# A change to a kernel

A Trainium2 kernel in raw Bass. Each change is traced through the code before it is run; then its result is given, and at the end why.

## The inputs

From the reference program:

~~~python
D_MODEL = 1024
BATCH = 1
SEQ = 512
DEPTH = 1
SSD_HEADS = 8
SSD_HEAD_DIM = 64
SSD_D = SSD_HEADS * SSD_HEAD_DIM
SSD_GROUPS = 2
SSD_STATE = 128
SSD_CONV = 4
SSD_CHUNK = 128
SSD_CONV_DIM = SSD_D + 2 * SSD_GROUPS * SSD_STATE
SSD_COLS = SSD_D + SSD_CONV_DIM + SSD_HEADS
RWKV_HEADS = 8
RWKV_HEAD_DIM = 64
RWKV_D = RWKV_HEADS * RWKV_HEAD_DIM
DECAY_LORA = 64
AAA_LORA = 64
GATE_LORA = 128
RWKV_COLS = 3 * RWKV_D + DECAY_LORA + AAA_LORA + GATE_LORA
RWKV_GN_EPS = 64e-5
D_MIX = SSD_D + RWKV_D
D_IN = SSD_COLS + RWKV_COLS
D_FF = 2816
FFN_CONV = 3
NORM_EPS = 1e-6
D_BRANCH = 512
N_BRANCHES = 3
EPS = 1e-6
GMLP_CHUNK = 128
GMLP_GROUPS = 4
GMLP_GDIM = D_BRANCH // GMLP_GROUPS
GLA_HEADS = 4
GLA_DK = D_BRANCH // 2 // GLA_HEADS
GLA_DV = D_BRANCH // GLA_HEADS
GLA_GATE_RANK = 16
GLA_GATE_TAU = 16.0
GLA_CHUNK = 64
DSA_HEADS = 4
DSA_HDIM = D_BRANCH // DSA_HEADS
DSA_IDX_HEADS = 4
DSA_IDX_DIM = 64
DSA_QBLOCK = 128
DSA_TOPK_MAX = 256
N_BUCKETS = 32
N_GROUPS = 4
def setup_inputs(seed=0):
    out = dict(first_inputs(seed))
    for name, value in second_inputs(seed + 1).items():
        if name != "x":
            out[name + "_2"] = value
    return out
def setup_inputs(seed=0):
    import zlib
    import numpy as np
    out = dict(_drawn_inputs(seed))
    spreads = {}
    factors = {'ssd_conv_b': 2.832,
     'rwkv_w2': 8.0,
     'rwkv_a0': 3.484,
     'rwkv_k_k': 3.451,
     'rwkv_ln_w': 3.072,
     'rwkv_ln_b': 6.892,
     'ffn_conv_b': 3.131,
     'b_mod_2': 4.463,
     'g_norm1_2': 3.131,
     'g_norm2_2': 3.572,
     'gmlp_ln_g_2': 8.0,
     'gmlp_ln_b_2': 27.74,
     'gmlp_b_s_2': 7.537,
     'gla_w_gate2_2': 4.394,
     'gla_b_gate_2': 8.0,
     'gla_norm_g_2': 8.0,
     'dsa_qnorm_g_2': 8.0,
     'dsa_knorm_g_2': 8.0,
     'rel_bias_2': 7.124,
     'b_branch_gate_2': 8.0,
     'b_group_2': 33.08,
     'b_router_2': 37.333}
    for name, (base, spread) in spreads.items():
        noise = np.random.default_rng([zlib.crc32(name.encode()), seed]).standard_normal(out[name].shape)
        drawn = base * np.exp(spread * noise) if base else spread * noise
        out[name] = __import__('jax').numpy.asarray(drawn.astype(out[name].dtype))
    for name, factor in factors.items():
        out[name] = (out[name] * factor).astype(out[name].dtype)
    return out
~~~

## The kernel

This version passes the check below. Parts that the changes do not touch are left out, as marked.

~~~python
from contextlib import ExitStack
import numpy as np
import concourse.bass as bass
from concourse import mybir
F32 = mybir.dt.float32
F32R = mybir.dt.float32r
I32 = mybir.dt.int32
ALU = mybir.AluOpType
ACT = mybir.ActivationFunctionType
AX = mybir.AxisListType
T = 512
P = 128
NT = T // P
D = 1024
KT = D // P
UNIT = 2048
CHUNK = UNIT // 2
RING = 2
PADW = 516
# ... lines 20 to 27 left out
CH = 64
# ... lines 29 to 36 left out
XS, BM, CM, DT, WA, GL, RR, KK_, VV, ZZ, N_PROJ = 0, 4, 6, 8, 9, 10, 11, 15, 19, 23, 28
# ... lines 38 to 48 left out
SMALL, N_SMALL = layout(
# ... lines 50 to 60 left out
def build(nc, units, fixed, x, skew, out):
    ctx = ExitStack()
    with ctx:
        ring = ctx.enter_context(nc.sbuf_tensor("weight_ring", [P, RING, UNIT], F32))
# ... lines 65 to 70 left out
        tiny = ctx.enter_context(nc.sbuf_tensor("tiny", [P, 1024], F32))
# ... lines 72 to 76 left out
        def sem(name):
            if name not in sems:
                sems[name] = ctx.enter_context(nc.semaphore(name))
            return sems[name]
        def C(name, rows=P, a=0, b=None):
            o, w = CONSTS[name]
            return fix[0:rows, C0 + o + a:C0 + o + (w if b is None else b)]
        def S(name, j=0, n=1, rows=P):
            o, _ = SMALL[name]
            return fix[0:rows, S0 + o + j:S0 + o + j + n]
        def M(name, r0=0, r1=P, a=0, b=None):
            o, w = MATS[name]
            return fix[r0:r1, M0 + o + a:M0 + o + (w if b is None else b)]
        def A(off, n=T, r0=0, r1=P):
            assert off + n <= n_arena, (off, n, n_arena)
            return arena[r0:r1, off:off + n]
# ... lines 93 to 97 left out
        free = [sem(f"bank{b}_free") for b in range(8)]
        used = [0] * 8
        place = {}
        def bank_of(what, k=0):
            return place[what, k][0]
        def filled(eng, what, k=0, it=None):
            b, n, per = place[what, k]
            eng.wait_ge(full[b], n + 1 if it is None else it * per + (n + 1))
        def emptied(eng, what, k=0, it=None):
            b, n, per = place[what, k]
            eng.wait_ge(free[b], n + 1 if it is None else it * per + (n + 1))
        def freed(what, k=0):
            return free[place[what, k][0]]
        class Chain:
            def __init__(self, eng, name):
                self.eng, self.sem, self.n, self.it, self.per = eng, sem(name), 0, None, 0
            def link(self, ins):
                self.n += 1
                ins.then_inc(self.sem, 1)
                self.eng.wait_ge(self.sem, self.n if self.it is None else self.it * self.per + self.n)
# ... lines 118 to 123 left out
        def part(name, off, cols, base=None):
            return nc.alloc_sbuf_tensor_at(name, [P, cols], F32R, offset=(arena_at if base is None else base) + 4 * off)
        class Weights:
            def __init__(self, name, off):
                self.hi, self.lo = part(name + "_hi", off, 2 * CHUNK), part(name + "_lo", off + 2 * CHUNK, 2 * CHUNK)
            def slot(self, q):
                c = slice(q % 2 * CHUNK, (q % 2 + 1) * CHUNK)
                return self.hi[:, c], self.lo[:, c]
        class Tiles:
            def __init__(self, name, n, lo_off, hi=None, hi_off=None):
                self.off = lo_off
                self.his = hi if hi is not None else part(name + "_hi", hi_off, n * T)
                self.los = part(name + "_lo", lo_off, n * T)
            def raw(self, k):
                return A(self.off + k * T)
            def hi(self, k):
                return self.his[:, k * T:(k + 1) * T]
            def lo(self, k):
                return self.los[:, k * T:(k + 1) * T]
        x_hi = part("normed_hi", 0, KT * T, xn_at)
        PROJ = 0
        YM = N_PROJ * PADW
        WK = YM + 8 * T
        def proj(t, r0=0, r1=P, shift=0):
            return A(PROJ + t * PADW + 3 - shift, T, r0, r1)
# ... lines 149 to 160 stand in the diff
            return A(WK + i * T, T, r0, r1)
        e_AT, e_BH, e_KH, e_BP, e_KP = range(5)
        pr_KK, pr_W, pr_P, pr_INV, pr_B = [A(WK + 8704 + i * T) for i in range(5)]
        def tm(i):
            return A(WK + 2560 + i * T).rearrange("p (t c) -> p t c", t=NT)
        t_A, t_BP, t_KP, t_V = range(4)
        TM_ORDER = ((t_A, t_BP, t_KP, t_V), (t_A, t_V, t_BP, t_KP))
        r_X, r_Z, r_LV, r_AT = [A(WK + 6656 + i * T) for i in range(4)]
# ... lines 169 to 181 left out
        def rows_of(i):
            return slice(i * CH, (i + 1) * CH)
# ... lines 184 to 186 left out
        SG = PROJ + ZZ * PADW
        mod_rows = proj(ZZ + 4)[:, 0:256]
        mod_rows2 = [[A(at_ + 256 * j, 256) for j in range(2)] for at_ in (28800, 17920)]
        MOD_COLS = 256
# ... lines 191 to 194 left out
        class Pair:
            def __init__(self, sub):
                self.hi, self.lo = (lambda i: acts.hi(2 * sub + i)), (lambda i: acts.lo(2 * sub + i))
# ... lines 198 to 250 left out
        v_rs = tiny[:, T:2 * T]
# ... lines 252 to 258 left out
        dec3 = small(96)
        expA = small(1)
        x_sums, x_rs = dec3[:, 0:NT], dec3[:, NT:2 * NT]
# ... lines 262 to 266 left out
        sel4 = small(1)
        c_last = small(32)
        mod = small(48)
# ... lines 270 to 276 stand in the diff
        rsum = small(4)
        rinv = small(4)
        rt_l = small(80)
        rt_w = [small(16) for _ in range(5)]
        rt_s = [small(4) for _ in range(8)]
# ... lines 282 to 293 left out
        slot, gid_m, gid, gid_f = late(4).bitcast(I32), late(9), late(3), late(9)
# ... lines 295 to 298 left out
        PSB = [ps[:, b, :] for b in range(8)]
        @block.tensor
        def _(pe):
            chunk = [0]
            def mm(o, l, r, start=True, stop=True):
                return nc.tensor.matmul(o, l, r, start=start, stop=stop)
            def tr(o, i):
                k = i.shape[0]
                return nc.tensor.transpose(o, i, C("ident", k, 0, k))
            def open_(what, k, b, it=None, per=0):
                if used[b]:
                    pe.wait_ge(free[b], used[b] if it is None else it * per + used[b])
                place[what, k] = (b, used[b], per)
                used[b] += 1
                return PSB[b]
            def close(last, what, k=0):
                last.then_inc(full[place[what, k][0]], 1)
            def take(weights, it=None, per=0):
                q = chunk[0]
                chunk[0] += 1
                pe.wait_ge(sem("split_ready"), q + 1 if it is None else it * per + (q + 1))
                return weights.slot(q)
            def norm_sum(what, srcs, ones, ready, b=4):
                o = open_(what, 0, b)
                for k, src in enumerate(srcs):
                    pe.wait_ge(*ready(k))
                    last = mm(o, ones, src, k == 0, k == len(srcs) - 1)
                close(last, what)
            n_rs = [0]
            def token_sums(what, srcs, ready, b=4):
                o = open_(what, 0, b)
                for k, src in enumerate(srcs):
                    pe.wait_ge(*ready(k))
# ... lines 332 to 335 left out
            def spread_rs(what, b=4):
                n_rs[0] += 1
                pe.wait_ge(sem("rstd_ready"), n_rs[0])
# ... lines 339 to 342 left out
            def tile_of(w, nk, width, col, rhs, o, first, ready=None):
                hi, lo = [part_.rearrange("p (k c) -> p k c", k=nk) for part_ in w]
                c = slice(col, col + P)
                for k in range(nk):
                    if ready:
                        pe.wait_ge(sem(ready), k + 1)
                    begun = mm(o, hi[:, k, c], rhs.hi(k), k == 0, False)
                    if first and k == 0:
# ... lines 351 to 356 stand in the diff
                    w = take(weights)
                    o = open_(what, t0, b0 + t0 % nb)
                    close(tile_of(w, KT, P, 0, rhs, o, True, None if i else ready), what, t0)
                    t0 += 1
            def modulation(i):
                if i:
# ... lines 363 to 366 left out
                    if i == N_MOD1:
                        last.then_inc(sem("mod_ready"), 1)
                        return
                rows_of_unit(i, W_MOD_UNIT + i, 7)
            def rows_of_unit(i, u, b):
                pe.wait_ge(sem(f"weights{u % RING}_loaded"), 16 * (u // RING + 1))
# ... lines 373 to 399 left out
            pe.wait_ge(sem("rstd_ready"), n_rs[0])
# ... lines 401 to 409 left out
            for i in range(3):
                for t in range(NT):
                    last = tr(o[:, (i * NT + t) * 8:(i * NT + t + 1) * 8], ym([0, 5, 2][i], 0, 8)[:, t * P:(t + 1) * P])
                    if i == 0 and t == 0:
                        last.then_inc(sem("split_used"), 1)
# ... lines 415 to 421 left out
            def prepare(m, step, b):
# ... lines 423 to 434 left out
                if step == 4:
                    norm_sum(f"sum_bonus{m}", [pr_INV], C("blk64"), lambda _: (sem("bonus_in"), m + 1), b)
# ... lines 437 to 517 left out
            for m in range(4):
# ... lines 519 to 629 left out
                for t in range(NT):
                    for e in range(2):
                        for step in range(2):
                            for i in range(2):
                                q, b = rows_of(i), 4 * e + t
                                if step == 0:
                                    mm(c8(o)[q, b, :], c8(r_AWW)[q, b, :], c8(r_RB)[q, b, :], True, False)
                                else:
                                    last = mm(c8(o)[q, b, :], tm(t_V)[q, t, rows_of(e)], c8(r_RK)[q, b, :], False, True)
                close(last, "ry_w", m)
# ... lines 640 to 645 stand in the diff
                o = open_(("s", cn), 0, 0)
                q = rows_of(cn % 2)
# ... lines 648 to 653 stand in the diff
                norm_sum(f"sum_y{m}", [ew(m)], C("blk64"),
                         lambda _: (freed(("rwkv_y", 1), m), place[("rwkv_y", 1), m][1] + 1), 4 + m % 2)
            for m in range(4):
                if m == 0:
                    for j in range(4):
                        emptied(pe, "ry_r", j)
                        emptied(pe, "ry_w", j)
                o = [open_(("rwkv_y", i), m, 2 * (m % 2) + i) for i in range(2)]
                for t in range(NT):
                    for i in range(2):
                        q, cn = rows_of(i), 2 * t + i
                        for e in range(2):
                            b = 4 * e + t
                            last = mm(c8(o[i])[rows_of(e), t, :], C("ident")[q, q], c8(proj(KK_ + m))[q, b, :], True, cn == 0)
                            if cn:
                                last = mm(c8(o[i])[rows_of(e), t, :], h_all[q, (cn - 1) // 2, 2 * m + e, :],
                                          c8(proj(RR + m))[q, b, :], False, True)
                        if t == NT - 1:
# ... lines 672 to 701 stand in the diff
            sums("sum_post_mix", sq8, "sq_post_mix")
            spread_rs("sum_post_mix")
            last_rows(0, 0)
# ... lines 705 to 707 left out
            def up(kind, phase, sub, it=None, ready=None):
# ... lines 709 to 1000 left out
            def expert_up(s):
# ... lines 1002 to 1005 left out
                hi, lo = [w[s % 3].rearrange("p (u h k c) -> p u h k c", u=2, h=2, k=KT) for w in (e_hi, e_lo)]
# ... lines 1007 to 1042 left out
        def _(act):
            n_rstd = [0]
            def f(o, i, func, **kw):
                return nc.scalar.activation(o, i, func, **kw)
            def rstd():
                n_rstd[0] += 1
                act.wait_ge(sem("variance_inverted"), n_rstd[0])
                f(v_rs[:, 0:P], v_tmp[:, 0:P], ACT.Sqrt).then_inc(sem("rstd_ready"), 1)
# ... lines 1051 to 1072 left out
            def evac(what, k, o, i=None, func=ACT.Copy, **kw):
                filled(act, what, k)
                f(o, PSB[bank_of(what, k)] if i is None else i, func, **kw).then_inc(freed(what, k), 1)
# ... lines 1076 to 1083 left out
            f(x_rs, x_rs, ACT.Sqrt).then_inc(sem("rstd_ready"), 1)
# ... lines 1085 to 1096 left out
            for t in range(N_PROJ - 1):
# ... lines 1098 to 1101 left out
                if t == 18:
                    f(expA[:, :], S("a_log"), ACT.Exp).then_inc(sem("exp_a_ready"), 1)
                    act.wait_ge(sem("dt_abs_ready"), 1)
                    f(ym(4, 0, 8), ym(3, 0, 8), ACT.Exp, scale=-1.0).then_inc(sem("dt_exp_ready"), 1)
                if t == 20:
                    act.wait_ge(sem("to_end_ready"), 1)
                    f(ym(3, 0, 8), ym(3, 0, 8), ACT.Exp).then_inc(sem("to_end_exp_ready"), 1)
            act.wait_ge(sem("mixed"), 2)
            f(A(TW, T, 0, CH), proj(WA, 0, CH), ACT.Tanh).then_inc(sem("tanh_ready"), 1)
            f(proj(GL), proj(GL), ACT.Sigmoid).then_inc(sem("sigmoid_ready"), 1)
            def prepare(m, step):
                if step == 1:
                    if m == 0:
                        act.wait_ge(sem("mixed"), 14)
                    f(pr_P, proj(KK_ + m), ACT.Square, scale=S("k_k", m)).then_inc(sem("sq_kk"), 1)
                    f(pr_KK, proj(KK_ + m), ACT.Copy, scale=S("k_k", m)).then_inc(sem("kk_scaled"), 1)
                    evac("a_low", m, pr_B, None, ACT.Sigmoid, bias=S("a0", m))
                    emptied(act, "a_low", m)
                    f(pr_INV, pr_B, ACT.Identity, scale=S("k_a", m), bias=one_ka[:, m:m + 1]).then_inc(sem("ka_ready"), 1)
                if step == 2:
                    evac("w_low", m, pr_W, None, ACT.Sigmoid, bias=S("w0", m))
                if step == 4:
                    act.wait_ge(sem("kk_inverted"), m + 1)
                    f(kk_rs, kk_rs, ACT.Sqrt).then_inc(sem("kk_rs_ready"), 1)
# ... lines 1126 to 1158 left out
            def ssd_gate_rows():
                act.wait_ge(sem("gated_ready"), 1)
                act.wait_ge(sem("sigmoid_ready"), 1)
                f(A(SG), proj(GL), ACT.Copy).then_inc(sem("sg_ready"), 1)
            for m in range(4):
# ... lines 1164 to 1180 left out
                evac("aww", m, r_AWW)
                evac("hh", m, h_all[:, :, 2 * m:2 * m + 2, :].rearrange("p t e i -> p e t i"),
                     PSB[bank_of("hh", m)].rearrange("p (e t i) -> p e t i", e=2, t=NT))
# ... lines 1184 to 1197 stand in the diff
            last_mod_row(0, 0)
            squares_of_x(lambda k: A(SQ1 + k * T), "sq_pre_ffn")
            rstd()
            round_hi(in_ff, "sum_pre_ffn")
            last_mod_row(0, 1)
            def silu_gates(j, phase, sub, it=None):
                for i in range(4):
# ... lines 1205 to 1208 left out
                    f(A(F_UB + i * PADW + 3), PSB[i], ACT.Copy).then_inc(freed("ffn_up", k), 1)
# ... lines 1210 to 1221 left out
            for k in range(KT):
                emptied(act, "ffn_down", ("last", 0, k))
                f(A(F_CMB + k * T), A(F_ACC + k * T), ACT.Square).then_inc(sem("sq_post_ffn"), 1)
# ... lines 1225 to 1233 left out
            act.wait_ge(sem("mod_added"), 1)
# ... lines 1235 to 1253 left out
            f(sq_qk, p2(DQ), ACT.Square).then_inc(sem("sq_qk"), 1)
            for lv in range(1, 8):
# ... lines 1256 to 1263 left out
                f(sq_qk, p2(DQ + lv), ACT.Square).then_inc(sem("sq_qk"), 1)
# ... lines 1265 to 1276 left out
            f(row_rs[1], row_rs[1], ACT.Sqrt).then_inc(sem("row_rs_ready"), 1)
            for hh in range(4):
                filled(act, "gla_o", hh)
                f(sq_gla[hh], PSB[bank_of("gla_o", hh)], ACT.Square).then_inc(sem("sq_gla"), 1)
# ... lines 1281 to 1283 left out
            f(row_rs[0], row_rs[0], ACT.Sqrt).then_inc(sem("row_rs_ready"), 1)
# ... lines 1285 to 1297 left out
            def gate(n, m):
                b = len(sig[n])
                if m >= b:
                    if n == 0:
                        emptied(act, ("branch", 0), m - b)
                    else:
                        act.wait_ge(sem("merged"), (n - 1) * KT + m - b + 1)
                if n == 0 and m == 3:
                    act.wait_ge(sem("relu_used"), 12)
                evac(("gates", n), m, sig[n][m % b], None, ACT.Sigmoid, bias=S("b_branch", n * KT + m))
# ... lines 1308 to 1362 left out
            def expert_hi(s, u):
                if s < NX:
                    c = slice(u * UNIT, (u + 1) * UNIT)
                    act.wait_ge(sem(f"expert{s % 3}_{u}_loaded"), 16 * (s // 3 + 1))
                    f(e_hi[s % 3][:, c], e_raw[s % 3][:, c], ACT.Copy).then_inc(sem("expert_hi"), 1)
            def rows_hi(b):
                for i in range(2):
                    c = slice(i * T, (i + 1) * T)
                    emptied(act, "rows", 2 * b + i)
                    f(xt_hi[xt_of(b)][:, c], xt_raw[xt_of(b)][:, c], ACT.Copy).then_inc(sem("rows_hi"), 1)
# ... lines 1373 to 1386 left out
        def _(dve):
            ch = Chain(dve, "vector_step")
# ... lines 1389 to 1391 left out
            def tt(o, a, b, op):
                return V.tensor_tensor(o, a, b, op)
            def ts(o, a, s1, s2=None, op0=ALU.mult, op1=None):
                return V.tensor_scalar(o, a, s1, s2, op0) if op1 is None else V.tensor_scalar(o, a, s1, s2, op0, op1)
            def stt(o, a, s1, b, op0, op1):
                return V.scalar_tensor_tensor(o, a, s1, b, op0, op1)
            def invert_variance(what, scale, add, op1=ALU.add, k=0):
                n_rstd[0] += 1
                filled(dve, what, k)
                V.tensor_scalar(v_tmp[:, 0:P], PSB[bank_of(what, k)][:, 0:P], scale, add, ALU.mult, op1).then_inc(freed(what, k), 1)
                emptied(dve, what, k)
                V.reciprocal(v_tmp[:, 0:P], v_tmp[:, 0:P]).then_inc(sem("variance_inverted"), 1)
            def rstd(what, scale, add, op1=ALU.add, k=0):
                invert_variance(what, scale, add, op1, k)
                filled(dve, ("rs", what))
                return PSB[bank_of(("rs", what))]
            n_hi = [0]
            def scaled_parts(tiles, what, rs, gain, ready, shift=None, source=None):
                for k in range(KT + 2):
                    if k < KT:
                        if source:
                            emptied(dve, source, k)
                        stt(tiles.raw(k), res[:, k, :], gain(k), rs, ALU.mult, ALU.mult)\
                            .then_inc(sem("scaled") if k < KT - 1 else freed(("rs", what)), 1)
                    if k >= 2:
                        j = k - 2
                        dve.wait_ge(sem("hi_rounded"), n_hi[0] + j + 1)
                        raw, hi = tiles.raw(j), tiles.hi(j).bitcast(F32)
                        if shift is None:
                            tt(tiles.lo(j), raw, hi, ALU.subtract).then_inc(sem(ready), 1)
                        else:
                            stt(tiles.lo(j), raw, shift(j), hi, ALU.add, ALU.subtract).then_inc(sem(ready), 1)
                n_hi[0] += KT
            def split(tiles, k, ready):
                link(V.tensor_copy(tiles.hi(k), tiles.raw(k)))
                tt(tiles.lo(k), tiles.raw(k), tiles.hi(k).bitcast(F32), ALU.subtract).then_inc(sem(ready), 1)
# ... lines 1428 to 1439 left out
            V.reciprocal(x_rs, x_rs).then_inc(sem("variance_inverted"), 1)
            dve.wait_ge(sem("params_loaded"), 16)
            filled(dve, ("rs", "sum_pre_mix"))
            scaled_parts(in1, "sum_pre_mix", PSB[bank_of(("rs", "sum_pre_mix"))], lambda k: S("g_pre_mix", k), "xn_ready",
                         source="x")
            pv = A(PROJ, N_PROJ * PADW).rearrange("p (t c) -> p t c", c=PADW)
            V.memset(pv[:, :, 0:3], 0.0).then_inc(sem("pads_zeroed"), 1)
            dve.wait_ge(sem("fixed_loaded"), 32)
            for name, o in [("strict64", k_strict), ("incl64", k_incl), ("level0t", k_level0t), ("ident", k_ident)] + \
# ... lines 1449 to 1454 stand in the diff
                buf = A(CONV + (t % 2) * T)
                link(ts(buf, proj(t), S("conv_w", 3 * 8 + t), S("conv_b", t), ALU.mult, ALU.add))
                link(stt(buf, proj(t, shift=1), S("conv_w", 2 * 8 + t), buf, ALU.mult, ALU.add))
                link(stt(buf, proj(t, shift=2), S("conv_w", 1 * 8 + t), buf, ALU.mult, ALU.add))
                link(stt(buf, proj(t, shift=3), S("conv_w", t), buf, ALU.mult, ALU.add))
                V.tensor_copy(proj(t), buf).then_inc(sem("conv_ready"), 1)
            dt, cs, de, t3, t4, t5, t6, t7 = [ym(i, 0, 8) for i in (0, 5, 2, 3, 4, 1, 6, 7)]
# ... lines 1462 to 1465 left out
            for i, t in enumerate([WA, GL] + list(range(RR, RR + 12))):
# ... lines 1467 to 1469 left out
                stt(proj(t), buf, S("mu", i), proj(t), ALU.mult, ALU.add).then_inc(sem("mixed"), 1)
                if i == 5:
# ... lines 1472 to 1478 left out
                    tt(four(t3), last, four(cs), ALU.subtract).then_inc(sem("to_end_ready"), 1)
# ... lines 1480 to 1482 left out
            def prepare(m, step):
                kt, rt, vt = proj(KK_ + m), proj(RR + m), proj(VV + m)
                if step == 2:
                    dve.wait_ge(sem("ka_ready"), m + 1)
                    link(tt(kt, kt, pr_INV, ALU.mult))
                    stt(pr_INV, rt, S("r_k", m), kt, ALU.mult, ALU.mult).then_inc(sem("bonus_in"), 1)
                if step == 3:
                    filled(dve, "kk_sums", m)
                    ts(kk_rs, PSB[bank_of("kk_sums", m)][:, 0:8], 1e-24, None, ALU.max).then_inc(freed("kk_sums", m), 1)
                    emptied(dve, "kk_sums", m)
                    V.reciprocal(kk_rs, kk_rs).then_inc(sem("kk_inverted"), 1)
                if step == 7 or m and step == 3:
                    emptied(dve, "w_low", m)
                    V.tensor_tensor_scan(pr_P, C("carry64"), pr_W, 0.0, ALU.mult, ALU.add).then_inc(sem("log_sums_ready"), 1)
                if step == 4:
                    filled(dve, f"sum_bonus{m}")
                    tt(ym(4 + m), vt, PSB[bank_of(f"sum_bonus{m}")], ALU.mult).then_inc(freed(f"sum_bonus{m}"), 1)
# ... lines 1500 to 1509 left out
            V.tensor_copy(dec3[:, :], PSB[bank_of("dec3")][:, 0:96]).then_inc(freed("dec3"), 1)
# ... lines 1511 to 1557 left out
            def gated(m):
                emptied(dve, "proj", ZZ + m)
                emptied(dve, "ssd_y", m)
                if m < 3:
                    link(tt(ym(m), ym(m), proj(ZZ + m), ALU.mult))
                else:
                    tt(ym(m), ym(m), proj(ZZ + m), ALU.mult).then_inc(sem("gated_ready"), 1)
                    dve.wait_ge(sem("gated_ready"), 1)
                tt(proj(XS + m), ym(m), ym(m), ALU.mult).then_inc(sem("sq_ssd"), 1)
            def ssd_norm(g):
                rs = PSB[bank_of(("rs", f"sum_ssd{g}"))]
# ... lines 1569 to 1576 stand in the diff
                dve.wait_ge(sem("pair_decay_ready"), h + 1)
                tt(xn[:, h, :], proj(CM + h // 4), xn[:, h, :], ALU.mult)
                tt(A(s_HB + (h % 4) * T), A(s_HB + (h % 4) * T), A(s_GT + (h // 4) * T), ALU.mult)\
                    .then_inc(sem("mt_ready"), 1)
# ... lines 1581 to 1591 left out
            def begin_pair(m):
# ... lines 1593 to 1600 left out
                tt(ew(e_BH), pr_B, pr_INV, ALU.mult).then_inc(sem("pair_begun"), 1)
# ... lines 1602 to 1605 left out
                tt(ct(ew(e_KP)), ct(ew(e_KH)), last, ALU.mult).then_inc(sem("pair_ready"), 1)
# ... lines 1607 to 1613 left out
            for m in range(4):
# ... lines 1615 to 1633 left out
                for lv in range(1, 6):
# ... lines 1635 to 1644 left out
                        if lv < 5:
                            tt(x, x, PSB[bank_of((f"XU{lv}", m), e)][:, 0:256], ALU.add)\
                                .then_inc(freed((f"XU{lv}", m), e), 1)
                    if m == 0 and lv == 1:
# ... lines 1649 to 1654 stand in the diff
                v4 = lambda a: a.rearrange("p (e t) i -> p e t i", e=2)
                link(tt(o, v4(rep8(k_ident)), v4(pls.unsqueeze(2).to_broadcast([P, 8, CH])), ALU.mult))
                if m < 3:
                    prepare(m + 1, 6)
                    begin_pair(m + 1)
# ... lines 1660 to 1675 stand in the diff
            link(V.tensor_copy(ids, ids_i))
            for m in range(4):
                for i in range(2):
# ... lines 1679 to 1699 stand in the diff
            n_add = [0]
            def add_normed(src, gain, what, rs):
                for k in range(KT + 1):
                    if k < KT:
                        stt(src(k), src(k), S(gain, k), rs, ALU.mult, ALU.mult)\
                            .then_inc(sem("term_ready") if k < KT - 1 else freed(("rs", what)), 1)
# ... lines 1706 to 1719 left out
            rs = rstd("sum_post_mix", 1.0 / D, 1e-6)
            add_normed(n_, "g_post_mix", "sum_post_mix", rs)
            def last_mod(g):
                c = slice(40 + 4 * g, 44 + 4 * g)
                filled(dve, "mod_columns", g)
                tt(mod[:, c], PSB[7][:, 0:4], S("b_mod", 40 + 4 * g, 4), ALU.add).then_inc(freed("mod_columns", g), 1)
            rs = rstd("sum_pre_ffn", 1.0 / D, 1e-6)
            scaled_parts(in_ff, "sum_pre_ffn", rs, lambda k: S("g_pre_ffn", k), "ffn_in_ready")
            def conv_gate(j, phase, sub, it=None):
# ... lines 1729 to 1734 left out
                for i in range(4):
# ... lines 1736 to 1739 left out
                    stt(c, u(2), tap(i, 0), c, ALU.mult, ALU.add).then_inc(sem("ffn_taps_used"), 1)
# ... lines 1741 to 1770 left out
            rs = rstd("sum_post_ffn", 1.0 / D, 1e-6)
            add_normed(acc, "g_post_ffn", "sum_post_ffn", rs)
            link(stt(gmod[:, :], mod[:, 8:8 + KT], 1.0, S("g1", 0, KT), ALU.add, ALU.mult))
            rs = rstd("sum_1", 1.0 / D, 1e-6)
# ... lines 1775 to 1778 left out
            for m in range(2):
                filled(dve, "forget", m)
                ts(bt[m], PSB[bank_of("forget", m)], S("b_gate", m), None, ALU.add).then_inc(freed("forget", m), 1)
# ... lines 1782 to 1803 left out
            rs = rstd("gmlp_var", 1.0 / T, 1e-6)
# ... lines 1805 to 2079 left out
            def scale_of(b):
                dve.wait_ge(sem(f"rows{b % 3}_loaded"), 16 * (b // 3 + 1))
                ts(x_scale[b % 2], C("ident"), xb[b % 3][:, D + 5:D + 6]).then_inc(sem("scale_ready"), 1)
# ... lines 2083 to 2134 left out
        def _(pool):
            ch = Chain(pool, "pool_step")
            unit, chunk = [0], [0]
            def unit_loaded(u, it=None, per=0):
                v = 16 * (u // RING + 1)
                pool.wait_ge(sem(f"weights{u % RING}_loaded"), v if it is None else it * (16 * per // RING) + v)
            def split_unit(weights, i, it=None, halves=2):
                u, q = unit[0] + i, chunk[0] + 2 * i
                unit_loaded(u, it, 2)
                for c in range(halves):
                    if i:
                        pool.wait_ge(sem("split_used"), q + c if it is None else it * 4 + (q + c))
                    raw = ring[:, u % RING, c * CHUNK:(c + 1) * CHUNK]
                    hi, lo = weights.slot(q + c)
# ... lines 2149 to 2152 left out
                    nc.gpsimd.tensor_tensor(lo, raw, hi.bitcast(F32), ALU.subtract).then_inc(sem("split_ready"), 1)
            def split_units(weights, n, between=0, last=2):
                split_unit(weights, 0)
                unit[0] += between
                times = (n - 1) // 2
                with pool.Fori(0, times) as it:
                    ch.enter(it, 4)
                    split_unit(weights, 1, it)
                    split_unit(weights, 2, it)
                ch.leave(times)
                if n % 2 == 0:
                    split_unit(weights, n - 1, None, last)
                unit[0] += n
                chunk[0] += 2 * n
            nc.gpsimd.iota(ids_i[:, 0:4], [[P, 4]], base=0, channel_multiplier=0).then_inc(sem("ids_ready"), 1)
            nc.gpsimd.iota(ids_i[:, 4:7], [[1, 3]], base=0, channel_multiplier=0).then_inc(sem("ids_ready"), 1)
            nc.gpsimd.iota(ids_i[:, 7:11], [[-1, 4]], base=4, channel_multiplier=0).then_inc(sem("ids_ready"), 1)
            split_units(w_in1, 14, last=1)
# ... lines 2171 to 2178 stand in the diff
            split_units(w_in2, 18, 2)
            filled(pool, "p2", 35)
            split_units(w_br[0], 2 * 6)
            filled(pool, "dsa_y", 3)
            split_units(w_br[2], 6 + 4)
# ... lines 2184 to 2200 left out
        def _(sp):
            for t in range(NT):
                sp.dma_start(A(XT + t * D, D), x[t * P:(t + 1) * P, :]).then_inc(sem(f"x{t}_loaded"), 16)
            for u in range(RING):
                sp.dma_start(ring[:, u, :], units[u, :, :]).then_inc(sem(f"weights{u}_loaded"), 16)
# ... lines 2206 to 2218 left out
            def load_unit(u):
# ... lines 2220 to 2222 left out
                else:
                    sp.wait_ge(sem("split_ready"), halves_split(before))
                sp.dma_start(ring[:, u % RING, :], units[place_of(u), :, :]).then_inc(sem(f"weights{u % RING}_loaded"), 16)
            def stream(first, end):
                times = (end - first) // RING
                with sp.Fori(0, times) as i:
                    for j in range(RING):
                        u = first + j
                        sp.wait_ge(sem("split_ready"), i * (2 * RING) + halves_split(u - RING))
                        sp.dma_start(ring[:, u % RING, :],
                                     units[bass.ds(RING * i + place_of(u), 1), :, :].rearrange("a p n -> (a p) n"))\
                            .then_inc(sem(f"weights{u % RING}_loaded"), 16)
# ... lines 2235 to 2301 left out
def _rwkv_tiles(a):
    r, w, k, v, lo, g = np.split(a, np.cumsum([512, 64, 512, 512, 64]), axis=-1)
# ... lines 2304 to 2373 left out
    for k, (_, n) in SMALL.items():
# ... lines 2375 to 2395 left out
~~~

## The check

Each version is built for the chip and then run in the instruction-level simulator with its race detector on. The run must end, and the outputs must be finite and agree with the reference within bounds. A version can fail by a data race, a semaphore race, a deadlock, NaN or inf, wrong values, a read of memory that it has not written, or a refusal by the build. The simulator fills memory that was never written with NaN and refuses most reads of bytes that still belong to an earlier tile. The race detector takes semaphore waits and drains, with what follows from them, as order. Queue order serves between TensorE's matmuls and transposes, except in the row-tile case below; on another engine it does not order a compute instruction's write after an earlier compute instruction's read, whatever the distance. It also counts as data races, when nothing orders them, two engines on one PSUM bank and 32-partition quadrant, reads included; two matmuls from different row tiles of one tiling mode into one bank and quadrant; and two Pool instructions in which different Q7 cores both read or both write the same 16 partitions, the cores being counted from each operand's start partition. A wait on an engine's compute instruction covers its earlier compute instructions. Most reads of SBUF or PSUM bytes last written under another tensor's name are refused, padding included.

## Change 1, to the kernel above

~~~diff
--- before.py
+++ after.py
@@ -149,12 +149,24 @@
         def ym(t, r0=0, r1=P):
             return A(YM + t * T, T, r0, r1)
         XT = PROJ
-        SQ1 = 8208
+        SQ1 = WK
         in1 = Tiles("in1", KT, WK, x_hi)
         w_in1 = Weights("w_in1", WK + 4096)
         CONV = WK + 8192
-        y1 = Tiles("y1", KT, YM, None, WK + 6144)
-        w_out1 = Weights("w_out1", WK + 2048)
+        class MixIn(Tiles):
+            def hi(self, k):
+                s = (0, 5, 6, 7, 1, 2, 3, 4)[k]
+                return self.his[:, s * T:(s + 1) * T]
+        class Triple:
+            def __init__(self, name, offs):
+                self.parts = [[part(f"{name}{i}_{n}", o, CHUNK) for n, o in zip(("hi", "lo"), pair)]
+                              for i, pair in enumerate(offs)]
+            def slot(self, q):
+                hi, lo = self.parts[q % 3]
+                return hi[:, :], lo[:, :]
+        y1 = MixIn("y1", KT, YM, None, WK + 6144)
+        w_out1 = Triple("w_out1", ((9808, 9808 + CHUNK), (WK + 4608, WK + 10240), (2064, 2064 + CHUNK)))
+        strips = A(30064, 64)
         s_XD, s_XS2, s_BT, s_SI, s_GT, s_HB = [
             WK + o for o in (0, 2048, 4096, 5120, -1024, 6656)]
         def ew(i, r0=0, r1=P):
@@ -270,7 +282,6 @@
         gmod = small(KT)
         qg = small(1)
         row_rs = [A(W2 + 3136 + i * P, P) for i in range(2)]
-        head_rs = dec3[:, 48:80]
         iw = small(16)
         top8 = small(24)
         nmax = small(4)
@@ -351,6 +362,16 @@
                         begun.then_inc(sem("split_used"), 1)
                     mm(o, lo[:, k, c], rhs.hi(k), False, False)
                     last = mm(o, hi[:, k, c], rhs.lo(k), False, k == nk - 1)
+                return last
+            def steps_of(w, rhs, o, ks, ready, used=None):
+                hi, lo = [part_.rearrange("p (k c) -> p k c", k=KT) for part_ in w]
+                for k in ks:
+                    pe.wait_ge(sem(ready), k + 1)
+                    begun = mm(o, hi[:, k, :], rhs.hi(k), k == 0, False)
+                    if k == used:
+                        begun.then_inc(sem("split_used"), 1)
+                    mm(o, lo[:, k, :], rhs.hi(k), False, False)
+                    last = mm(o, hi[:, k, :], rhs.lo(k), False, k == KT - 1)
                 return last
             def project(what, n_units, weights, rhs, t0=0, b0=0, nb=4, ready=None, left_out=0):
                 for i in range(2 * n_units - left_out):
@@ -640,6 +661,20 @@
             modulation(N_MOD1)
             emptied(pe, "hh", 3)
             emptied(pe, "gt", 3)
+            w_mix, o_mix = [None] * KT, [None] * KT
+            def open_mix(t):
+                w_mix[t] = take(w_out1)
+                if t == 1:
+                    pe.wait_ge(sem("mod_added"), 1)
+                o_mix[t] = open_("mix", t, (6, 7, 5, 4, 0, 1, 2, 3)[t])
+            def mix(t, ks, used=None):
+                last = steps_of(w_mix[t], y1, o_mix[t], ks, "y_ready", used)
+                if ks[-1] == KT - 1:
+                    close(last, "mix", t)
+            def gate(m):
+                if m == 0:
+                    pe.wait_ge(sem("sg_ready"), 1)
+                close(mm(open_("gate", m, 1 + m % 3), M("g2m", a=m * P, b=(m + 1) * P), A(SG)), "gate", m)
             for cn in range(1, NC - 1):
                 if cn > 1:
                     emptied(pe, ("s", cn - 1))
@@ -648,6 +683,12 @@
                 for h in range(8):
                     last = mm(o[rows_of(1 - cn % 2), h * CH:(h + 1) * CH], gt_all[q, cn // 2, h, :], h_all[q, (cn - 1) // 2, h, :])
                 close(last, ("s", cn))
+                if cn <= 4:
+                    gate(cn - 1)
+                else:
+                    if cn == 5:
+                        open_mix(0)
+                    mix(0, (0,) if cn == 5 else (1,), 0)
             emptied(pe, ("s", NC - 2))
             def sum_y(m):
                 emptied(pe, ("rwkv_y", 0), m)
@@ -672,30 +713,38 @@
                             close(last, ("rwkv_y", i), m)
                 if m:
                     sum_y(m - 1)
+            mix(0, (2, 3))
             sum_y(3)
-            pe.wait_ge(sem("sg_ready"), 1)
-            for m in range(4):
-                close(mm(open_("gate", m, 4 + m), M("g2m", a=m * P, b=(m + 1) * P), A(SG)), "gate", m)
-            o = open_("head_squares", 0, 0)
+            open_mix(1)
+            mix(1, (0, 1))
+            o = open_("head_sums", 0, 4)
             for m in range(4):
                 pe.wait_ge(sem("sq_y"), m + 1)
-                for t in range(NT):
-                    c = 2 * (m * NT + t)
-                    last = mm(o[:, c:c + 2], proj(VV + m)[:, t * P:(t + 1) * P], C("blk64")[:, 0::CH])
-            close(last, "head_squares")
-            pe.wait_ge(sem("head_rs_ready"), 1)
+                for j in range(4):
+                    last = mm(o[32 * j:32 * j + 32, 0:P], strips[:, 24 - 8 * m:56 - 8 * m], proj(KK_ + m)[:, j * P:(j + 1) * P],
+                              m == 0, m == 3)
+            close(last, "head_sums")
+            mix(1, (2, 3))
+            n_rs[0] += 1
+            pe.wait_ge(sem("rstd_ready"), n_rs[0])
             for m in range(4):
                 o = open_("y_rs", m, m)
-                for t in range(NT):
-                    for e in range(2):
-                        c = 2 * (m * NT + t) + e
-                        last = mm(o[e * CH:(e + 1) * CH, t * P:(t + 1) * P],
-                                  head_rs[:, c:c + 1].to_broadcast([P, CH]), C("ident"))
+                for j in range(4):
+                    a = 32 * j + 8 * m
+                    last = mm(o[:, j * P:(j + 1) * P], C("ident", P, a, a + 8)[:, 0::4].unsqueeze(2).to_broadcast([P, 2, CH]),
+                              v_rs[:, 0:P])
                 close(last, "y_rs", m)
-            pe.wait_ge(sem("ssd_out_ready"), 2)
-            for g in range(2):
-                emptied(pe, ("rs", f"sum_ssd{g}"))
-            project("mix", 4, w_out1, y1, ready="y_ready")
+            open_mix(2)
+            mix(2, (0, 1))
+            for k in range(4, KT):
+                mix(0, (k,))
+                mix(1, (k,), KT - 1)
+                if k in (5, 6):
+                    mix(2, (k - 3,))
+            for t in range(2, KT):
+                if t > 2:
+                    open_mix(t)
+                mix(t, range(4 if t == 2 else 0, KT), 4 if t == 2 else 0)
             def sums(what, names, ready):
                 token_sums(what, names, lambda k: (sem(ready), k + 1))
             sq8 = [A(SQ1 + k * T) for k in range(KT)]
@@ -1184,14 +1233,18 @@
                 evac("ry_r", m, proj(RR + m))
                 evac("ry_w", m, proj(KK_ + m))
             for m in range(4):
+                evac("gate", m, ew(5 + m))
+            for m in range(4):
                 for i in range(2):
                     filled(act, ("rwkv_y", i), m)
                     f(chunks(ew(m), i), c8(PSB[2 * (m % 2) + i])[:, 0:NT, :], ACT.Copy).then_inc(freed(("rwkv_y", i), m), 1)
             for m in range(4):
                 emptied(act, f"sum_y{m}")
-                f(proj(VV + m), ew(m), ACT.Square).then_inc(sem("sq_y"), 1)
-            act.wait_ge(sem("head_inverted"), 1)
-            f(head_rs, head_rs, ACT.Sqrt).then_inc(sem("head_rs_ready"), 1)
+                f(proj(KK_ + m), ew(m), ACT.Square).then_inc(sem("sq_y"), 1)
+            rstd()
+            for m in range(4):
+                act.wait_ge(sem("y_joined"), m + 1)
+                f(y1.hi(4 + m), y1.raw(4 + m), ACT.Copy).then_inc(sem("y_rounded"), 1)
             for k in range(KT):
                 evac("mix", k, xn[:, k, :])
             rstd()
@@ -1449,6 +1502,9 @@
                     [(f"level{i}", k_level[i]) for i in range(6)]:
                 link(tt(o, C(name, b=CH), C(name, a=CH), ALU.add))
             V.tensor_reduce(sel4[:, :], C("ident")[:, 0::32], AX.X, ALU.add)
+            link(V.memset(strips, 0.0))
+            V.tensor_copy(strips[:, 24:32].rearrange("p (e d) -> p e d", e=2),
+                          C("blk64")[:, 0::CH].unsqueeze(2).to_broadcast([P, 2, 4]))
             link(ts(one_ka[:, :], S("k_a", 0, 4), -1.0, 1.0, ALU.mult, ALU.add))
             for t in range(8):
                 emptied(dve, "proj", t)
@@ -1569,8 +1625,8 @@
                 filled(dve, ("rs", f"sum_ssd{g}"))
                 for i in range(2):
                     m = 2 * g + i
-                    stt(ym(m), ym(m), S("ssd_norm", m), rs, ALU.mult, ALU.mult)\
-                        .then_inc(freed(("rs", f"sum_ssd{g}")) if i else sem("ssd_out_ready"), 1)
+                    last = stt(ym(m), ym(m), S("ssd_norm", m), rs, ALU.mult, ALU.mult)
+                last.then_inc(freed(("rs", f"sum_ssd{g}")), 1)
             log_decays(0)
             log_decays(1)
             for h in range(8):
@@ -1649,6 +1705,8 @@
                         ssd_norm(1)
                     if m < 3:
                         prepare(m + 1, lv)
+                    elif lv < 5:
+                        split(y1, lv - 1, "y_ready")
                 masked_gram("rkT", m, r_RK, k_incl)
                 emptied(dve, "last_decay", m)
                 o = gt_all[:, :, 2 * m:2 * m + 2, :].rearrange("p t e i -> p e t i")
@@ -1660,16 +1718,20 @@
                 filled(dve, "gt", m)
                 tt(o, o, PSB[bank_of("gt", m)].rearrange("p (e t i) -> p e t i", e=2, t=NT), ALU.add).then_inc(freed("gt", m), 1)
             emptied(dve, "hh", 3)
-            for k in range(4):
-                split(y1, k, "y_ready")
+            dve.wait_ge(sem("mod_ready"), 1)
+            tt(mod[:, 0:40], PSB[7][:, MOD_COLS:MOD_COLS + 40], S("b_mod", 0, 40), ALU.add).then_inc(sem("mod_added"), 1)
+            gate_of = lambda m: ew(5 + m)
             for cn in range(1, NC - 1):
                 filled(dve, ("s", cn))
                 q = rows_of(1 - cn % 2)
                 o = h_all[q, cn // 2, :, :]
                 tt(o, o, PSB[bank_of(("s", cn))][q, :].rearrange("p (h i) -> p h i", h=8), ALU.add)\
                     .then_inc(freed(("s", cn)), 1)
-            dve.wait_ge(sem("mod_ready"), 1)
-            tt(mod[:, 0:40], PSB[7][:, MOD_COLS:MOD_COLS + 40], S("b_mod", 0, 40), ALU.add).then_inc(sem("mod_added"), 1)
+                if cn >= 3:
+                    m = cn - 3
+                    emptied(dve, "gate", m)
+                    emptied(dve, f"sum_bonus{m}")
+                    stt(ym(4 + m), ym(4 + m), S("ln_b", m), gate_of(m), ALU.add, ALU.mult)
             dve.wait_ge(sem("mod_added"), 1)
             link(stt(gm2, mod[:, 32:40], 1.0, S("g2", 0, KT), ALU.add, ALU.mult))
             dve.wait_ge(sem("ids_ready"), 3)
@@ -1679,21 +1741,23 @@
                     emptied(dve, ("rwkv_y", i), m)
                 filled(dve, f"sum_y{m}")
                 stt(ew(m), PSB[bank_of(f"sum_y{m}")], -1.0 / CH, ew(m), ALU.mult, ALU.add).then_inc(freed(f"sum_y{m}"), 1)
-            filled(dve, "head_squares")
-            ts(head_rs, PSB[bank_of("head_squares")][:, 0:32], 1.0 / CH, 64e-5, ALU.mult, ALU.add).then_inc(freed("head_squares"), 1)
-            emptied(dve, "head_squares")
-            V.reciprocal(head_rs, head_rs).then_inc(sem("head_inverted"), 1)
-            for m in range(4):
-                y = ew(m)
-                filled(dve, "y_rs", m)
-                stt(y, y, S("ln_w", m), PSB[bank_of("y_rs", m)], ALU.mult, ALU.mult).then_inc(freed("y_rs", m), 1)
-                emptied(dve, "y_rs", m)
-                emptied(dve, f"sum_bonus{m}")
-                link(stt(y, y, S("ln_b", m), ym(4 + m), ALU.add, ALU.add))
-                filled(dve, "gate", m)
-                tt(ym(4 + m), y, PSB[bank_of("gate", m)], ALU.mult).then_inc(freed("gate", m), 1)
-                emptied(dve, "gate", m)
-                split(y1, 4 + m, "y_ready")
+            def gated_y(m):
+                emptied(dve, f"sum_y{m}")
+                stt(proj(RR + m), ew(m), S("ln_w", m), gate_of(m), ALU.mult, ALU.mult)
+            gated_y(0)
+            gated_y(1)
+            invert_variance("head_sums", 1.0 / CH, 64e-5)
+            gated_y(2)
+            link(stt(proj(RR + 3), ew(3), S("ln_w", 3), gate_of(3), ALU.mult, ALU.mult))
+            for m in range(5):
+                if m < 4:
+                    filled(dve, "y_rs", m)
+                    tt(proj(RR + m), proj(RR + m), PSB[bank_of("y_rs", m)], ALU.mult).then_inc(freed("y_rs", m), 1)
+                    emptied(dve, "y_rs", m)
+                    tt(ym(4 + m), proj(RR + m), ym(4 + m), ALU.add).then_inc(sem("y_joined"), 1)
+                if m:
+                    dve.wait_ge(sem("y_rounded"), m)
+                    tt(y1.lo(3 + m), y1.raw(3 + m), y1.hi(3 + m).bitcast(F32), ALU.subtract).then_inc(sem("y_ready"), 1)
             x_ = lambda k: res[:, k, :]
             n_ = lambda k: xn[:, k, :]
             sq = lambda k: A(SQ1 + k * T)
@@ -2171,8 +2235,20 @@
             pool.wait_ge(sem("split_ready"), 2 * 14 - 1)
             nc.gpsimd.iota(token, [[P, NT]], base=0, channel_multiplier=1).then_inc(sem("split_ready"), 1)
             unit[0] += N_MOD1
-            filled(pool, "ry_w", 3)
-            split_units(w_out1, 4)
+            filled(pool, ("U5", 3), 1)
+            for q in range(KT):
+                if q % 2 == 0:
+                    unit_loaded(unit[0] + q // 2)
+                if q == 2:
+                    filled(pool, "ry_w", 3)
+                if q > 2:
+                    pool.wait_ge(sem("split_used"), chunk[0] + q - 1)
+                raw = ring[:, (unit[0] + q // 2) % RING, q % 2 * CHUNK:(q % 2 + 1) * CHUNK]
+                hi, lo = w_out1.slot(chunk[0] + q)
+                ch.link(nc.gpsimd.tensor_scalar(hi, raw, 1.0, 1.0, ALU.mult, ALU.mult))
+                nc.gpsimd.tensor_tensor(lo, raw, hi.bitcast(F32), ALU.subtract).then_inc(sem("split_ready"), 1)
+            unit[0] += 4
+            chunk[0] += KT
             filled(pool, "mix", KT - 1)
             split_units(w_ff, 3 * NF, 2)
             filled(pool, "ffn_down", ("last", 0, KT - 1))
~~~

### Trace

1. Hunks in order.
 - Layout: `SQ1` moves to `WK`; `MixIn` permutes y1's hi slots; `Triple` gives w_out1 three slots; `strips = A(30064, 64)`.
 - `head_rs` is dropped.
 - PE: `steps_of`, `open_mix`, `mix`, `gate`. Gates go to banks 1, 2, 3, 1 and mix to banks 6, 7, 5, 4, 0, 1, 2, 3. `head_sums` (bank 4) and a new `y_rs` replace the head-squares path.
 - ACT: gates evacuate to `ew(5+m)`; squares go to `proj(KK_+m)`; `rstd()` and `y_rounded` are added.
 - DVE: strips setup, `ssd_norm` without `ssd_out_ready`, splits 0..3 inside m=3, `mod_added` earlier, bonus folding, `gated_y`, the join loop.
 - Pool: a hand-written loop of 8 chunks.

2. Addresses, in fp32 columns. YM = 28*516 = 14448 and WK = 18544. RR tiles span 5679..7739, KK 7743..9803, VV 9807..11867, SG 11868..12380. Slot 0 is 9808..11856, inside VV and short of SG. Slot 1 is 23152..24176 and 28784..29808. Slot 2 is 2064..4112, which is BM and CM. y1.hi spans 24688..28784, touching slot 1's lo without overlap. `ew(5..8)`, taken as `WK + i*T` (its return line is printed), spans 21104..23152 and ends where slot 1's hi begins. These live sets are disjoint.

3. Which slot takes which chunk? w_in1 advances Pool's `chunk[0]` by 28, so mix chunk t uses slot (28+t)%3: t=0 slot 1, t=1 slot 2, t=2 slot 0, t=3 slot 1. Split_ready also reaches 28, because the token iota supplies the increment for the skipped half. On PE the transpose supplies the 28th `split_used`. PE's matching counter step is left out, but the old `take(w_out1)` needed the same value.

4. Can Pool overwrite a slot still being read? For q>2 it waits `split_used >= 28+q-1`. At q=3 (slot of t=0) the value is 30. Increment 29 is t=0's first matmul; increment 30 sits on `mix(1, (k,), KT - 1)` at k=7, issued after `mix(0, (7,))`. Matmuls complete in program order, so chunk 0 is finished. At q=4 the value is 31, on t=2's k=4, after t=1's k=7. At q=5 it is 32, on t=3's k=0, after t=2 ended. At q=7 it is 34, on t=5's k=0, after t=4. The partial calls `mix(2,(0,1))`, `mix(2,(2,))` and `mix(2,(3,))` carry no increment, and `mix(0,(1,),0)` never meets k==0. Each chunk increments once: closed.

5. First fills. q=0 waits `filled(pool, ("U5", 3), 1)` and writes 23152.. and pr_INV/pr_B (28784..29808). Those pr tiles last serve `begin_pair(3)`, at the end of m=2, ahead of the m=3 levels. The printed layout puts `s_BT`, `s_SI` and w_in1's hi at 23152..24176, between tm's end and r_X; the uses of `s_BT` and `s_SI` are in left-out lines. VV's printed DVE reader is `prepare(3, 4)`, done during m=2.

6. Early splits. For m=3, lv 1..4, `split(y1, lv-1)` writes hi at slots 0, 5, 6, 7: 24688, then pr_KK 27248, pr_W 27760, pr_P 28272. No printed `prepare` follows for a fourth pair. The printed layout puts `s_SI` and w_in1's lo at 24688..25200; the uses of `s_SI` are in left-out lines. `ym(0..3)` come from `ssd_norm`, the last of them during m=0, and many links lie between. Removing `ssd_out_ready` leaves no printed waiter, since PE's wait went too. Mix waits `y_ready >= k+1`, and the increments come in order 0..7.

7. Does bank 7 collide? `open_mix(1)` waits `mod_added`, set by the DVE read of `PSB[7]`. That read now precedes the ("s", cn) work, and its `mod_ready` comes from PE's `modulation(N_MOD1)`, issued earlier. No cycle arises.

8. Gates. PE does gate 0..3 at cn=1..4, and gate 3 reopens bank 1 after ACT frees gate 0. ACT writes tm's old bytes after `filled`, a wait covering PE's earlier tm reads. DVE asks for gate m at cn=m+3, two trips after PE issued it. ACT evacuates gates before rwkv_y, and PE opens rwkv_y banks after them. Closed.

9. `head_sums`: strips columns 24..27 are head e=0 and 28..31 are e=1, the rest zero after a linked memset. The slice `24-8m:56-8m` has 32 columns (m=3: 0..32), so row 32j+8m+4e+d receives head (m,e)'s sum for token block j. m is outer and j inner: each j is its own quadrant with `start` at m=0. The Trainium skill's PSUM page says such a clear covers the bank over the written quadrants only, so the other j groups survive. All 128 rows are written before `invert_variance` reads `[:, 0:P]`.

10. Are the squares safe? ACT writes `proj(KK_+m)` after `sum_y{m}` is emptied; PE's rwkv_y reads of KK precede the sum_y matmul. Bank 4's reopening waits on its free count.

11. `y_rs`: stationary columns a and a+4, each broadcast 64 times, make 128 columns; a+8 reaches at most 128. Output partition 64e+i takes row 32j+8m+4e of `v_rs`, the row of step 9. Each j is a single start/stop matmul on its own columns, so nothing partial is lost. The stationary operand is [P,2,64] with inner step 0: element steps along the partition, which the SBUF page permits. `n_rs`, DVE's `n_rstd` and ACT's `n_rstd` all rise by one before the post-mix norm.

12. Arithmetic: `ym(4+m)` becomes (bonus+ln_b)*gate, RR becomes centred*ln_w*gate, then times rs and summed: the old gate*(y*ln_w*rs+ln_b+bonus). DVE's RR write follows the sum_y wait covering PE's rwkv_y reads; the link after the fourth product covers the three unlinked ones.

13. Join loop. m=0 joins k=4. At m=1 it joins k=5, then waits `y_rounded` 1 and writes lo(4). At m=4 it only finishes lo(7). ACT waits `y_joined` m+1 before copying raw to hi. The in-place lo write follows ACT's read through `y_rounded`, and the same wait carries DVE's own sum. hi(4..7) fall on r_X..r_AT, dead by then.

14. Banks 0..3 for mix 4..7 wait for y_rs to be freed, banks 5 and 4 for sum_y and head_sums. ACT's mix evacuations come after its joins; no earlier PE step needs them. No cycle.

15. `SQ1 = WK` keeps squares off slot 0 (old 8208..12304 overlapped it). New squares span 18544..22640, below slot 1; the ew and gate reads there end before mix closes. The placement of w_ff and in_ff against this range is left out, as is whether anything else touches 30064..30128.

16. Forecast: no printed line gives a failure. The riskiest new access is Pool refilling a slot of interleaved mix chunks, closed by the increment on `mix(1, (k,), KT - 1)`. What remains is aliasing in unprinted layout (23152, 24688, 30064, the feed-forward buffers), where a data race would come first. A pass is the likelier result.

Verdict before the run: it passes the check (chance of passing: 77 in 100).

### Result

The version was refused by the build.

~~~text
AssertionError: matmul: the stationary operand (lhsT) lowers to [[9153, 128], [4, 2], [0, 64]], which must be a [K, M] pattern with exactly one free dimension (got 3 dims including the partition dim); slice or rearrange lhsT so its free dims merge (the compiler back end: "RHS AP can only have one free dimension")
  line 2469, in kernel: build(nc, *aps, skew, out)
  line 311, in build: @block.tensor
  line 734, in _: last = mm(o[:, j * P:(j + 1) * P], C("ident", P, a, a + 8)[:, 0::4].unsqueeze(2).to_broadcast([P, 2, CH]),
  line 315, in mm: return nc.tensor.matmul(o, l, r, start=start, stop=stop)
~~~

## Trying a fix

The build refuses the stationary operand at `last = mm(o[:, j * P:(j + 1) * P], C("ident", ...)`. In `[[9153, 128], [4, 2], [0, 64]]`, the first pair is the 128 partitions, and the other two are free dimensions: `[:, 0::4]` takes columns `a` and `a + 4`, step 4 and count 2, and `to_broadcast([P, 2, CH])` repeats each 64 times at step 0. No single step gives 64 equal columns and then 64 of the next, so the two cannot merge. Change 1 wrote this line; step 11 counted the 128 columns and passed the nested pattern. A repair needs one free dimension while row `32j + 8m + 4e` still reaches partitions `64e..64e+63`. One product per head half, as in the removed `y_rs` loop, supplies it without new storage. No other printed matmul of the change has a nested stationary operand.

~~~diff
--- before.py
+++ after.py
@@ -731,7 +731,8 @@
                 o = open_("y_rs", m, m)
                 for j in range(4):
-                    a = 32 * j + 8 * m
-                    last = mm(o[:, j * P:(j + 1) * P], C("ident", P, a, a + 8)[:, 0::4].unsqueeze(2).to_broadcast([P, 2, CH]),
-                              v_rs[:, 0:P])
+                    for e in range(2):
+                        a = 32 * j + 8 * m + 4 * e
+                        last = mm(o[e * CH:(e + 1) * CH, j * P:(j + 1) * P], C("ident", P, a, a + 1).to_broadcast([P, CH]),
+                                  v_rs[:, 0:P])
                 close(last, "y_rs", m)
             open_mix(2)
~~~

The operand becomes one column repeated at step 0, the form that the removed `head_rs` product used. The two halves write partitions 0..63 and 64..127 of one bank with K = 128, so they share the row tile; each is complete alone, so a cleared bit loses nothing. The last product still closes the bank, and no count moves. The remaining risk is a fault that the refusal hid, in unprinted aliasing at 23152, 24688 or 30064. A pass is likelier. Chance of passing: 76 in 100.

The patched version failed with a data race.

~~~text
RaceCondition: Single-core race (core 0)
WRITE(w_out12_hi_59) without proper synchronization with prior op WRITE(arena) which is DVE instruction #427, but this WRITE is only synchronized with DVE instructions through #422.
Prior Instruction I-11420 : DVE TensorTensor wait:S[bank2_full]>=43 out=[dt.float32@arena_set+3072:[[30176, 128], [1, 256]]] in=[dt.float32@psum_set+1024:[[4096, 128], [1, 256]], dt.float32@fixed_data_set+640:[[9153, 128], [0, 4], [1, 64]]] op=AluOpType.mult  update:S[bank2_free]++1
[cut]
~~~

### A second try, on top of the first

The operand refusal is gone; the race it hid now shows. The write is Pool's `hi` into `w_out12_hi`, part 2 of `w_out1`, arena 2064..3088. Because `chunk[0]` is 28, `q % 3` gives part 2 at loop step q = 1, where only `filled(pool, ("U5", 3), 1)` has been waited. DVE #427 multiplies bank 2 by a mask into arena 3072..3328, overlapping 16 columns, and the wait reaches only #422. That is likely `masked_gram("rkT", 3, r_RK, k_incl)`, which follows the levels; the address of `r_RK` is left out. The change puts `filled(pool, "ry_w", 3)` at q = 2, one chunk late. This repair puts it before part 2 is written: `ry_w` reads `r_RK`, so it follows that write and PE's own reads. Waiting at q = 1 keeps the early first chunk.

~~~diff
--- before.py
+++ after.py
@@ -2241,5 +2241,5 @@
                 if q % 2 == 0:
                     unit_loaded(unit[0] + q // 2)
-                if q == 2:
+                if q == 1:
                     filled(pool, "ry_w", 3)
                 if q > 2:
~~~

The `ry_w` matmuls of m = 3 consume `r_RK`, so their completion orders the DVE write and PE's reads before Pool fills part 2, and part 0 at q = 2 stays covered. PE takes no chunk before closing `ry_w`, so no cycle appears. Counts are unchanged. The main risk is that a later access meets another early write: part 1 at 23152 and 28784 at q = 0, or the early `y1` splits. On balance a pass is somewhat likelier. Chance of passing: 66 in 100.

The patched version passed the check.

The run confirms both patches together under the check; the patched version was not run on a chip. It does not show which line is DVE #427: naming `masked_gram("rkT", 3, r_RK, k_incl)` was a guess at left-out lines. The second patch cures the race and gives up chunk 1's fill before `ry_w` 3. Reordering the `Triple` pairs so that 2064 is filled at q = 2 would leave another pair to be filled at q = 1, and whether its bytes are free by then rests on left-out lines.

## Why change 1 failed

Two rules decide the case. The builder's message, quoting the compiler back end, allows a matmul's stationary operand one free dimension. Before the change the single-column `head_rs[:, c:c + 1].to_broadcast([P, CH])` kept to it.

The second fault was hidden by the refusal. A buffer that takes over arena bytes may be filled by a compute instruction only once semaphore waits or drains, with what follows from them, cover the last write of their former contents and the last read of them by another instruction, on every engine. Pool's wait on `("U5", 3)` covers what PE had waited for by then, and DVE was still to write there. Before the change `filled(pool, "ry_w", 3)` stood ahead of the whole of `split_units(w_out1, 4)`. In the printed order `ry_w` closes last for m = 3, so PE's earlier reads are complete with it; that its wait also covers the reported write is borne out by the passing run.

On a chip. The build refuses this version, so no program exists and nothing reaches a chip.

The trace in hindsight. Step 11 went wrong on the operand. It reached "The stationary operand is [P,2,64] with inner step 0" and closed it with "element steps along the partition, which the SBUF page permits". That passage tells how later dimensions are addressed; how many of them a stationary operand may have is a separate rule, which the build's message gives. Other stationary operands in the changed lines, `strips[:, 24 - 8 * m:56 - 8 * m]`, `hi[:, k, :]` and `M("g2m", ...)`, each have one free dimension. The index and output arithmetic in the step holds: the largest a + 8 is 128.

Step 5 was incomplete, and the second run shows that it mattered. It checked the first fills of q=0 and q=2 but not of q=1, although step 3 had placed mix chunk 1 in slot 2 and step 2 had given that slot's columns. Asking what still writes or reads there after U5 would have led to the left-out layout, and to a wait that did not cover it. The patched version fills slot 2 after the wait on `ry_w` 3.

Step 16's "no printed line gives a failure" does not hold, since the refused `y_rs` operand is printed. The step ranked a data race as the first danger. The build refusal came before it, and the race came next, in a slot that the step's list of doubtful addresses, 23152, 24688 and 30064, leaves out.

To carry over. When a change gives a matmul a new stationary operand made by striding and broadcasting, write out its [step, count] list and check that the free dimensions merge into one. How a pattern is addressed and whether this operand accepts it are two separate questions. When a rotating buffer is laid over older data, check the first fill of every slot, in the order in which the counter reaches them, against the last write and read of the bytes beneath.
